# A change to a kernel

A Trainium2 kernel in raw Bass. Each change is traced through the code before it is run; then its result is given, and at the end why.

## The inputs

From the reference program:

~~~python
D_MODEL = 1024
BATCH = 1
SEQ = 256
DEPTH = 2
EPS = 1e-6
M_HEADS = 4
M_DH = D_MODEL // 8
M_W = M_HEADS * M_DH
M_CHUNK = 128
CONV_K = 4
B_HEADS = 8
B_DH = D_MODEL // 16
B_W = B_HEADS * B_DH
MOBA_BLOCK = 256
MOBA_TOPK = 3
MOBA_QCHUNK = 64
C_HEADS = 8
C_DH = D_MODEL // 16
C_VDH = 2 * C_DH
C_W = C_HEADS * C_VDH
C_QBLOCK = 128
PEER_HEADS = 8
PEER_NKEYS = 128
PEER_N = PEER_NKEYS * PEER_NKEYS
PEER_DK = 256
PEER_TOPK = 16
PEER_TOK_CHUNK = 128
IN_EVEN = 4 * M_W + 2 * M_HEADS + 3 * B_W
MIX_EVEN = M_W + B_W
IN_ODD = 4 * C_HEADS * C_DH + C_HEADS * C_VDH
N_EVEN = (DEPTH + 1) // 2
N_ODD = DEPTH // 2
DEPTH_2 = 1
HEAD_DIM = 64
MEM_LEN = 256
GRID_W = 64
NA_HEADS = D_MODEL // (2 * HEAD_DIM)
NA_WIN_ROWS = 8
NA_WIN_COLS = 16
DIL_PAIRS = ((128, 1), (512, 4), (2048, 16))
DIL_GROUPS = len(DIL_PAIRS)
DIL_HEADS_PER_GROUP = D_MODEL // (4 * HEAD_DIM)
DIL_HEADS = DIL_GROUPS * DIL_HEADS_PER_GROUP
DIL_BLOCK = 128
MEM_HEADS = 4
T5_BUCKETS = 32
T5_MAX_DIST = 1024
def setup_inputs(seed=0):
    out = dict(first_inputs(seed))
    for name, value in second_inputs(seed + 1).items():
        if name != "x":
            out[name + "_2"] = value
    return out
def setup_inputs(seed=0):
    import zlib
    import numpy as np
    out = dict(_drawn_inputs(seed))
    spreads = {}
    factors = {'norm_mix_g': 2.987,
     'ev_igate_b': 8.0,
     'ev_mnorm_g': 2.896,
     'ev_qn_g': 3.937,
     'ev_kn_g': 5.23,
     'od_qn_g': 4.071,
     'od_kn_g': 3.066,
     'g_mix_2': 2.908,
     'qk_gain_2': 3.791,
     't5_table_2': 3.173,
     'g_mem_2': 8.0,
     'b_r1_2': 50.44,
     'b_r2_2': 27.112,
     'od_onorm_g': 3.363,
     'na_rpb_2': 5.596,
     'g_ffn_2': 8.0}
    for name, (base, spread) in spreads.items():
        noise = np.random.default_rng([zlib.crc32(name.encode()), seed]).standard_normal(out[name].shape)
        drawn = base * np.exp(spread * noise) if base else spread * noise
        out[name] = jnp.asarray(drawn.astype(out[name].dtype))
    for name, factor in factors.items():
        out[name] = (out[name] * factor).astype(out[name].dtype)
    return out
~~~

## The kernel

This version passes the check below. Parts that the changes do not touch are left out, as marked.

~~~python
import math
from contextlib import ExitStack
import numpy as np
import concourse.bass as bass
from concourse import mybir
F32 = mybir.dt.float32
U32 = mybir.dt.uint32
ALU = mybir.AluOpType
ACT = mybir.ActivationFunctionType
AX = mybir.AxisListType
P = 128
D = 1024
S = 256
T = S // P
KT = D // P
# ... lines 16 to 23 left out
GRID_W, NA_KR, NA_KC = 64, 15, 31
# ... lines 25 to 43 left out
C_ID, C_DIST, C_MASKT, C_NAM, C_BLK, C_IOTA = 0, 128, 512, 768, 832, 960
# ... lines 45 to 49 left out
G_EVQ, G_EVK, G_ODQ, G_ODK, G_NAQ, G_NAK, G_DLQ, G_DLK, G_MMQ, G_MMK = range(10)
# ... lines 51 to 83 left out
def weight_stream():
# ... lines 85 to 95 left out
    def vec(n):
# ... lines 97 to 136 left out
def attention_segments(stage, v):
# ... lines 138 to 144 left out
        for i, (qt, kt, b, bias, val) in enumerate(parts):
            segs.append(dict(u=u, i=i, q=qt[b:b + 64, :], k=kt[b:b + 64, :], bias=bias, v=val, first=i == 0,
                             last=i == len(parts) - 1, keys=(P, S) if bias[0] == "alibi" else (S, S)))
    if stage == "moba":
        for h in range(B_HEADS):
            qt, base = head(8, h)
            kt, _ = head(12, h)
            bias = ("alibi", [dist[:, (1 - t) * P:(1 - t) * P + (t + 1) * P] for t in range(T)], -slope(h))
            unit(4 + h // 2, base, [(qt, kt, base, bias, (v["zn"], 1024 + 64 * h))])
    if stage == "block2":
        for h in range(NA_HEADS):
            qt, base = head(0, h)
            kt, _ = head(4, h)
            bias = ("add", [na_bias[:, h, (2 - 2 * t) * GRID_W:(2 - 2 * t) * GRID_W + S] for t in range(T)])
# ... lines 159 to 172 left out
def program(nc, a, out):
    ctx = ExitStack()
    with ctx:
        ctx.enter_context(nc.allow_non_contiguous_dma(reason="small parameter columns"))
        def sb(name, shape, dt=F32):
            return ctx.enter_context(nc.sbuf_tensor(name, shape, dt))
        def sem(name):
            return ctx.enter_context(nc.semaphore(name))
# ... lines 181 to 190 left out
        work = arena[:, 30720:32768]
# ... lines 192 to 195 left out
        gains = cst[:, C_GAIN:C_GAIN + 10]
# ... lines 197 to 205 left out
        eps = sb("eps", [P, 1])
# ... lines 207 to 212 left out
        ident = cst[:, C_ID:C_ID + P]
# ... lines 214 to 218 left out
        blk = cst[:, C_BLK:C_BLK + P]
# ... lines 220 to 237 left out
        def zt2(c):
            b, c = (zbuf, c) if c < 16 else (mod, c - 16)
            return b[:, c * S:(c + 2) * S]
        zn = zbuf[:, 4096:4096 + T * 1536].rearrange("p (t n) -> p t n", t=T)
        gp = ctx.enter_context(nc.psum_tensor("gp", [P, 2, 512], F32))
        sp_ = ctx.enter_context(nc.psum_tensor("scores", [P, 2, 512], F32))
        tp = ctx.enter_context(nc.psum_tensor("turned", [P, 2, 512], F32))
# ... lines 245 to 254 left out
        gemm_moved = sem("gemm_moved")
# ... lines 256 to 261 left out
        turn_moved = sem("turn_moved")
        qk_sq = sem("qk_sq")
        qk_sum = sem("qk_sum")
        qk_root = sem("qk_root")
        qk_inv = sem("qk_inv")
        qk_spread = sem("qk_spread")
        qk_done = sem("qk_done")
# ... lines 269 to 289 left out
        gates_c = sem("gates_c")
        mm_s = sem("ml_scores")
        mm_b = sem("ml_bcast")
        mm_arg = sem("ml_arg")
        mm_exp = sem("ml_exp")
        mm_p = sem("ml_p")
        mm_o = sem("ml_o")
        mm_read = sem("ml_read")
        em_ready = sem("em_ready")
        sig_done = sem("sig_done")
        hn_sq = sem("hn_sq")
        hn_rt = sem("hn_rt")
        keys_in = sem("keys_in")
        scale_ready = sem("scale_ready")
        keys_t = sem("keys_t")
# ... lines 305 to 354 left out
        mem_in = sem("mem_in")
# ... lines 356 to 386 left out
        phase_slots = {}
        for n, (name, _, _) in enumerate(slots):
            phase_slots.setdefault(name, []).append(n)
        vec_slots = phase_slots["vec"]
        turns_of = dict(ada=(2, 0, 3, 1), vec=(2, 3), lead=(0, 1), last=(2, 3, 1, 0))
        place, before, use, taken, held = [], [], [], {}, [0] * RING
# ... lines 393 to 416 left out
        def group_end(n):
            return group_of[n, len(slots[n][2]) - 1] + 1
        def slot_free(engine, n):
            if n in vec_slots:
                engine.wait_ge(acc_done, vec_slots.index(n) + 1)
            else:
                engine.wait_ge(gemm_done, group_end(n))
# ... lines 424 to 436 left out
        att = {s: attention_segments(s, views) for s in ("moba", "block2")}
        seg_base, unit_base, nsegs, nunits = {}, {}, 0, 0
        for s_name in ("moba", "block2"):
# ... lines 440 to 442 left out
        LAG = {"moba": 3, "block2": 5}
# ... lines 444 to 447 left out
        logits = {"moba": [work[:, CH * i:CH * (i + 1)] for i in range(4)],
                  "block2": [work[:, 0:3 * CH], flat_h[:, 0:3 * CH]]}
        turned_p = {"moba": [y[:, t, CH:2 * CH] for t in range(T)],
                    "block2": [work[:, 3 * CH:4 * CH], flat_h[:, 3 * CH:4 * CH]]}
        def logit(stage_name, sg, j, t):
            slots_ = logits[stage_name]
            if stage_name == "moba":
# ... lines 455 to 457 left out
        def unit_logits(stage_name, u, t=None):
            un = units_of(stage_name)[u]
            j = un["first"]
            if stage_name == "moba":
# ... lines 462 to 466 left out
        def score_bank(j):
            return (sp_, gp)[j // 2 % 2][:, j % 2, :]
        def units_of(stage_name):
            return att[stage_name][0]
        def logit_slots(stage_name):
            return 4 if stage_name == "moba" else 6
        QK = {"moba": [(8, G_EVQ), (10, G_EVQ), (12, G_EVK), (14, G_EVK)],
              "block2": [(0, G_NAQ), (2, G_NAQ), (4, G_NAK), (6, G_NAK), (8, G_DLQ), (10, G_DLQ), (12, G_DLQ),
# ... lines 475 to 480 stand in the diff
        for s_name in ("moba", "block2"):
            qk_base[s_name] = n
            qk_bank[s_name] = n // 4
            n += len(QK[s_name])
# ... lines 485 to 511 left out
        mo_sig = tk[:, 1536:2560].rearrange("p (t n) -> p t n", t=T)
# ... lines 513 to 571 left out
        def _(sync):
# ... lines 573 to 601 left out
            for n in range(2):
                held = len(slots) - RING + n
                sync.wait_ge(gemm_done, group_end(held))
# ... lines 605 to 650 left out
        def _(pool):
            own = [0]
            def link(ins):
                own[0] += 1
                ins.then_inc(pool_own, 1)
                pool.wait_ge(pool_own, own[0])
# ... lines 657 to 661 left out
            def divide_rows(stage_name):
                units, segs = att[stage_name]
                u0 = unit_base[stage_name]
                for i, sg in enumerate(segs):
# ... lines 666 to 669 left out
                    if sg["keys"][0] == S:
                        c0 = CH * (i % 6 % 3)
                        rows = logits[stage_name][i % 6 // 3][:, c0:c0 + CH].rearrange("p (t n) -> p t n", t=T)
                        pool.tensor_tensor(rows, rows, inv.unsqueeze(2).to_broadcast([P, T, S]), ALU.mult).then_inc(scale_ready, 1)
# ... lines 674 to 736 left out
        def _(pe):
            def project(name, part=slice(None), tile=None):
                for n in phase_slots[name][part]:
# ... lines 740 to 743 left out
                    for j, grp in enumerate(groups):
# ... lines 745 to 747 left out
                        if g >= 2:
                            pe.wait_ge(gemm_moved, g - 1)
                        bank = gp[:, g % 2, :]
                        if grp[0] == "part":
                            for kk in range(2):
                                for j in range(4):
                                    k = 2 * j + kk
                                    mm = pe.matmul(bank[32 * j:32 * (j + 1), :], cact[:, k:k + 1].to_broadcast([P, 32]), w[:, k, :],
                                                   start=kk == 0, stop=kk == 1, skip_group_check=True)
                        elif grp[0] == "quarters":
                            pe.wait_ge(gemm_moved, g)
                            m = grp[1]
                            pe.matmul(bank, quarter.to_broadcast([P, P]), ada_part[m % 2], start=True, stop=False)
                            mm = pe.matmul(bank, ident[0:24, m:m + 1].to_broadcast([24, P]), ada_b[:, :], start=False, stop=True)
                        elif grp[0] in ("sum", "row"):
                            i = vec_slots.index(n)
                            r = 32 * (grp[2] % 4)
                            pe.wait_ge(acc_done, i + 1)
                            if grp[0] == "sum":
                                mm = pe.matmul(bank, ones1[:, 0:1].to_broadcast([P, P]), weighed_w[i], start=True, stop=True)
                            else:
                                mm = pe.matmul(bank[r:r + 1, :], ones1[:, 0:1], weighed_w[i], start=True, stop=True)
                        elif grp[0] == "rows":
# ... lines 771 to 773 left out
                        elif grp[0] == "tile0":
# ... lines 775 to 778 left out
                        elif grp[0] == "rows2":
# ... lines 780 to 789 left out
            def keep_clock(name, n):
                pe.wait_ge(gemm_moved, last_group[name])
                for _ in range(n):
                    pe.matmul(gp[:, 0, :], ident, cst[:, 0:512], start=True, stop=True)
# ... lines 794 to 797 left out
            def turn_rows(rows, halves=2):
                for b in range(halves):
# ... lines 800 to 802 left out
                    for c in range(4):
                        k = 4 * b + c
                        mm = pe.transpose(tp[:, n % 2, c * P:(c + 1) * P], rows[:, k * P:(k + 1) * P], ident)
# ... lines 806 to 808 left out
                pe.wait_ge(h_ready, T * (n + 1))
                turn(h)
            def hT_ready():
                pe.wait_ge(turn_moved, turned[0])
# ... lines 813 to 819 stand in the diff
                if j == 0:
                    pe.wait_ge(qk_inv, qk_bank[stage_name] + b + 1)
                if i >= 2:
# ... lines 823 to 837 stand in the diff
                         (7, 0, (), (10, 11)), (7, 1, (), ())]
                for m, tile, sums, spreads in steps:
                    project("in2", slice(m, m + 1), tile=tile)
                    for i in sums:
                        head_sum("block2", i)
                    for i in spreads:
                        head_spread("block2", i)
            def attention(stage_name):
# ... lines 846 to 857 left out
                def turn_weights(i):
# ... lines 859 to 862 left out
                    for c in range(T):
                        for t in range(T):
                            if c * P < sg["keys"][t]:
                                mm = pe.transpose(tp[:, i % 2, c * S + t * P:c * S + (t + 1) * P],
                                                  logit(stage_name, sg, i, t)[:, c * P:(c + 1) * P], ident)
# ... lines 868 to 892 left out
            def gate_columns():
# ... lines 894 to 896 left out
                for c, row in enumerate((G_, EM_)):
                    for t in range(T):
                        mm = pe.transpose(tp[:, 0, 4 * (2 * c + t):4 * (2 * c + t) + 4], row[:, t * P:(t + 1) * P], ident[0:4, 0:4])
                mm.then_inc(gates_t, 1)
            def mlstm():
                pe.wait_ge(silu_done, 8)
                pe.wait_ge(gates_c, 1)
                def scores(hh):
# ... lines 905 to 908 left out
                    pe.matmul(tp[:, hh % 2, 0:S], ident[0:4, hh:hh + 1].to_broadcast([4, P]), NM_,
                              start=True, stop=True).then_inc(mm_b, 1)
                    pe.matmul(sp_[:, hh % 2, 0:S], k[:, 0:P], q, start=True, stop=True)
                    pe.matmul(sp_[:, hh % 2, S:S + P], k[:, P:S], q[:, P:S], start=True, stop=True).then_inc(mm_s, 1)
                scores(0)
# ... lines 914 to 919 stand in the diff
                    pt = ml_p[:, hh % 2, :]
                    o = op[:, hh % 2, :]
                    for rhs, c0, w in ((None, 0, P), (ones1, S, 1)):
                        for t in range(T):
                            for u in range(t + 1):
                                r = ones1[:, 0:1] if rhs is not None else zn[:, u, P * hh:P * (hh + 1)]
# ... lines 926 to 931 stand in the diff
                else:
                    pe.wait_ge(loaded, 16 * (NLOADS + 1))
                for c in range(2):
                    mm = pe.transpose(sp_[:, 1, c * P:(c + 1) * P], keys[:, c, :], ident)
# ... lines 936 to 965 left out
            def spread_ada(i):
# ... lines 967 to 970 left out
                pe.matmul(gp[:, i % 2, :], quarter[r:r + 1, :].to_broadcast([1, P]), ada_rows[r:r + 1, m // 4, :],
                          start=True, stop=True).then_inc(ada_spread, 1)
            def spread_columns():
                pe.wait_ge(ada_moved, 6)
                for m in range(4):
                    r = 32 * m
                    bank = (gp, tp)[m // 2][:, m % 2, :]
# ... lines 978 to 1021 left out
            def sum_squares(t, j):
                pe.wait_ge(d_sq, 4 * t + j + 1)
                pe.matmul(sp_[32 * j:32 * (j + 1), 0, :], blk[:, 48:80], soft[j % 2], start=True, stop=True).then_inc(d_sqsum, 1)
# ... lines 1025 to 1102 left out
            def memory_part(j, half):
                q = q_of(T, j)
                w = ring1[j].rearrange("p (k c) -> p k c", k=KT)
                if half == 0:
                    pe.wait_ge(w1_in[j], 16 * (q // 2 + 1))
                    pe.wait_ge(d_moved, q - 1)
                for k in range(KT):
                    if j == 0:
                        mm = pe.matmul(gp[:, j, half * S:(half + 1) * S], w[:, k, half * P:(half + 1) * P], hT[:, k, :],
                                       start=k == 0, stop=k == KT - 1)
                    else:
                        mm = pe.matmul(gp[:, j, half * S:(half + 1) * S], hT[:, k, half * P:(half + 1) * P], w[:, k, :],
                                       start=k == 0, stop=k == KT - 1)
                if half == 1:
                    mm.then_inc(d_mm, 1)
            def memory_rows():
# ... lines 1119 to 1122 left out
                for j in range(2):
                    for half in range(2):
                        rows_to(THIRD + 43 + 4 * j + 2 * half)
                        hT_ready()
                        memory_part(j, half)
# ... lines 1128 to 1133 left out
            keep_clock("ada", 6)
# ... lines 1135 to 1137 left out
            for g in range(DIL_GROUPS):
                mm = pe.matmul((tp if g < 2 else op)[0:DIL_HPG, g % 2, 0:TW], t5_tab[:, g * DIL_HPG:(g + 1) * DIL_HPG], t5_hot,
                               start=True, stop=True)
            mm.then_inc(t5_mm, 1)
            gates()
            for m in range(7):
                project("in0", slice(m, m + 1))
                if m == 1:
# ... lines 1146 to 1154 stand in the diff
            attention("moba")
            hT_ready()
            pe.wait_ge(o_read, 4)
            for t in range(T):
                project("out0", tile=t)
            project("vec", slice(14, 16))
# ... lines 1161 to 1164 left out
            for m in range(RING):
                project("wq0", slice(m, m + 1))
                if m == 0:
                    project("vec", slice(16, 18))
                pe.wait_ge(gemm_moved, group_of[phase_slots["wq0"][m], 0] + 1)
                score_first(m)
            project("vec", slice(18, 20))
# ... lines 1172 to 1177 left out
            keep_clock("wq0", 8)
# ... lines 1179 to 1182 left out
            pe.wait_ge(qk_done, qk_base["block2"] + len(QK["block2"]))
            pe.wait_ge(gemm_moved, last_group["in2"])
# ... lines 1185 to 1195 left out
            def expert(s0, i):
                e2 = s0 // 3
                for j in range(2):
                    pe.wait_ge(p_in[s0 + j], i * 16 + (pieces_in(s0 + j) + 16))
                    w = moe_slot[s0 + j].rearrange("p (k c) -> p k c", k=KT)
                    for b in range(2):
                        if not (isinstance(i, int) and e2 == 0):
                            pe.wait_ge(e_act, i * 4 + (2 * e2 + b - 1))
                        bank = (sp_ if j == 0 else gp)[:, b, :]
# ... lines 1205 to 1225 left out
            pe.matmul(tp[:, 0, N_EXP:2 * N_EXP], earlier, picked[:, 1, :], start=False, stop=True).then_inc(rank_done, 1)
            pe.wait_ge(over_ready, 1)
            pe.matmul(tp[:, 1, 0:1], all_ones, over[:, 0:1], start=True, stop=True).then_inc(over_sum, 1)
# ... lines 1229 to 1274 left out
            def turn_sel(p, before):
                pe.wait_ge(sel_ready, p + 1)
                for t in range(T):
                    if before:
                        pe.wait_ge(scat_read, p * 4 - (1 - t))
                    pe.transpose(tp[:, t, 0:P], selg[:, t, :], ident).then_inc(selt_done, 1)
# ... lines 1281 to 1324 left out
        def _(act):
            own = [0]
            def link(ins):
                own[0] += 1
                ins.then_inc(act_own, 1)
                act.wait_ge(act_own, own[0])
            def move(name, part=slice(None), tile=None):
                for n in phase_slots[name][part]:
                    for i, grp in enumerate(slots[n][2]):
                        if tile is not None and i != tile:
                            continue
                        g = group_of[n, i]
                        act.wait_ge(gemm_done, g + 1)
                        bank = gp[:, g % 2, :]
                        if grp[0] == "part":
                            dst = ada_part[grp[1] % 2]
                        elif grp[0] == "quarters":
                            dst = mod[:, grp[1] * CH:(grp[1] + 1) * CH]
                        elif grp[0] == "sum":
                            _, l, m = grp
                            dst = mod[:, m * CH:(m + 1) * CH] if m < 10 else g2[:, l, (m - 10) * CH:(m - 9) * CH]
                        elif grp[0] == "row":
                            r = 32 * (grp[2] % 4)
                            dst, bank = ada_rows[r:r + 1, grp[2] // 4, :], bank[r:r + 1, :]
                        elif grp[0] == "cols":
                            dst = zt2(grp[2])
                        elif grp[0] == "tile0":
                            dst = zbuf[:, grp[2] * S:(grp[2] + 4) * S].rearrange("p (c n) -> p c n", c=4)[:, :, 0:P]
                            bank = bank.rearrange("p (c n) -> p c n", c=4)
                        else:
                            buf, c0 = grp[2]
                            buf = zn if buf == "zn" else y
                            if grp[0] == "rows":
                                dst = buf[:, grp[1], c0:c0 + CH]
                            else:
                                dst = buf[:, :, c0:c0 + S]
                                bank = bank.rearrange("p (t n) -> p t n", t=T)
                        act.activation(dst, bank, ACT.Copy).then_inc(gemm_moved, 1)
# ... lines 1363 to 1366 left out
            def move_turned_rows(t, halves=2):
                for b in range(halves):
                    n = turned[0]
                    act.wait_ge(turn_done, n + 1)
                    act.activation(hT[:, 4 * b:4 * b + 4, t * P:(t + 1) * P],
                                   tp[:, n % 2, :].rearrange("p (c n) -> p c n", c=4), ACT.Copy).then_inc(turn_moved, 1)
                    turned[0] += 1
            def norm(n):
                act.wait_ge(sumsq, norm_count(n))
                act.activation(small[:, 62:64], small[:, 60:62], ACT.Sqrt).then_inc(rootd, 1)
            def head_square(stage_name, i):
                n0 = qk_base[stage_name]
                if i >= 2:
                    act.wait_ge(qk_sum, n0 + i - 1)
# ... lines 1381 to 1392 stand in the diff
                for m, tile, squares, bank in steps:
                    move("in2", slice(m, m + 1), tile=tile)
                    if squares:
                        act.wait_ge(gemm_moved, group_end(phase_slots["in2"][m]))
                    for i in squares:
                        head_square("block2", i)
                    if bank is not None:
                        head_root("block2", bank)
            def attention(stage_name):
# ... lines 1402 to 1405 left out
                for j in range(len(segs) + lag):
                    i = j - lag
                    if 0 <= i < len(segs):
# ... lines 1409 to 1413 left out
                        if q0:
                            act.activation(pt[:, 0:S], tp[:, i % 2, 0:S], ACT.Copy)
                            act.activation(pt[:, S + P:2 * S], tp[:, i % 2, S + P:2 * S], ACT.Copy).then_inc(t_moved, 1)
                        else:
                            act.activation(pt, tp[:, i % 2, :], ACT.Copy).then_inc(t_moved, 1)
                    if j < len(segs) and segs[j]["last"]:
                        u = segs[j]["u"]
                        act.wait_ge(m_done, u0 + u + 1)
                        for t in range(T):
                            lp = unit_logits(stage_name, u, t)
                            k = 2 * (u % 4) + t
                            ins = act.activation(lp, lp, ACT.Exp, bias=nmax[:, k:k + 1], accum_out=den[:, k:k + 1])
                        ins.then_inc(e_done, 1)
            def gates_in():
                act.wait_ge(gates_mm, 1)
                for part, (dst, c) in enumerate(((I_, 0), (F_, 1))):
                    ins = act.activation(dst, sp_[0:4, part, 0:S], ACT.Identity, bias=gate_b[:, c:c + 1])
                ins.then_inc(gates_f, 1)
            def gates_rest():
                act.wait_ge(gates_e, 1)
                link(act.activation(E_, A_, ACT.Exp, scale=-1.0))
                act.activation(E_, E_, ACT.Ln, bias=ones1[0:4, 0:1]).then_inc(gates_l, 1)
            def gates_out():
                act.wait_ge(gates_e, 2)
                act.activation(EM_, EM_, ACT.Exp, scale=-1.0).then_inc(em_ready, 1)
            def move_gates():
                act.wait_ge(gates_t, 1)
                act.activation(small[:, 0:16], tp[:, 0, 0:16], ACT.Copy).then_inc(gates_c, 1)
            def silu(c):
                act.wait_ge(conv_done, c + 1)
                act.activation(zt(c), work[:, (c % CONVS) * S:(c % CONVS + 1) * S], ACT.Silu).then_inc(silu_done, 1)
            def mlstm():
                act.wait_ge(gates_c, 1)
                for hh in range(M_HEADS):
                    act.wait_ge(mm_arg, hh + 1)
                    arg = ml_arg[:, hh % 2, :]
                    act.activation(arg[:, 0:S], arg[:, 0:S], ACT.Exp, bias=ml_cols[:, 0, 0, hh:hh + 1])
                    act.activation(arg[:, S:S + P], arg[:, S:S + P], ACT.Exp, bias=ml_cols[:, 0, 1, hh:hh + 1]).then_inc(mm_exp, 1)
                act.activation(mo_sig, zn[:, :, 512:1024], ACT.Sigmoid).then_inc(sig_done, 1)
                act.wait_ge(hn_sq, 1)
                act.activation(small[:, 32:40], small[:, 24:32], ACT.Sqrt).then_inc(hn_rt, 1)
# ... lines 1455 to 1470 left out
            def weigh_row(n):
# ... lines 1472 to 1479 left out
                act.activation(diag[:, n % DIAGS, :], ident, ACT.Copy, scale=coef[:, c:c + 1]).then_inc(diag_ready, 1)
# ... lines 1481 to 1486 left out
            def tile_root(n):
                act.wait_ge(d_sumsq, n + 1)
                act.activation(small[:, 21:22], small[:, 20:21], ACT.Sqrt).then_inc(d_root, 1)
            def first_layer_rows():
                for s in range(2, 110):
# ... lines 1492 to 1496 left out
                    if s >= 26 and (s - 26) % 4 == 0 and (s - 26) // 4 < 6:
                        i = (s - 26) // 4
                        act.wait_ge(ada_spread, i + 1)
                        act.activation(mod[:, (4 + i) * CH:(5 + i) * CH], gp[:, i % 2, :], ACT.Copy).then_inc(ada_moved, 1)
# ... lines 1501 to 1511 left out
            def move_turned_tile(t, first, shifted):
                for b in range(2):
                    act.wait_ge(d_turned, first + b + 1)
                    dst = hT[:, 4 * b:4 * b + 4, t * P:(t + 1) * P]
                    if not shifted:
                        act.activation(dst, tp[:, b, :].rearrange("p (c n) -> p c n", c=4), ACT.Copy).then_inc(d_hT, 1)
                        continue
                    act.wait_ge(modc_ready, 1)
                    for c in range(4):
                        k = 4 * b + c
                        ins = act.activation(dst[:, c, :], tp[:, b, c * P:(c + 1) * P], ACT.Identity,
                                             scale=modc[:, KT + k:KT + k + 1], bias=modc[:, k:k + 1])
# ... lines 1524 to 1547 left out
            def second_layer(t):
                base = SLOTS * (t + 1)
                for s in range(2, 110):
# ... lines 1551 to 1561 left out
                    if s == 27:
                        act.wait_ge(d_sqsum, 4 * t + 4)
                        act.activation(root64, sp_[:, 0, :], ACT.Sqrt, scale=1.0 / 64, bias=eps[:, 0:1]).then_inc(d_sqroot, 1)
                    if 40 <= s < 40 + 2 * C_HEADS and s % 2 == 0:
# ... lines 1566 to 1569 left out
                        for c in range(2):
                            k = 2 * (hh % 4) + c
                            part = soft[n % 3][:, c * S:c * S + nk]
                            ins = act.activation(part, part, ACT.Exp, bias=nmax[:, k:k + 1], accum_out=den[:, k:k + 1])
                        ins.then_inc(a_exp, 1)
                    if 42 <= s < 42 + 2 * C_HEADS and s % 2 == 0:
# ... lines 1576 to 1581 left out
                        act.activation(softT[hh % 2][:, 0:w], tp[:, hh % 2, 0:w], ACT.Copy).then_inc(a_moved, 1)
                    if s == 61:
                        act.wait_ge(d_ysq, t + 1)
                        act.activation(small[:, 0:8], small[:, 0:8], ACT.Sqrt).then_inc(d_yroot, 1)
# ... lines 1586 to 1599 left out
            def memory_rows():
# ... lines 1601 to 1607 left out
                act.activation(zt2(22), gp[:, 0, :], ACT.Copy).then_inc(d_moved, 1)
                rows_to(THIRD + 52)
                act.wait_ge(d_mm, q_of(T, 2))
                act.activation(memv, gp[:, 1, :].rearrange("p (t n) -> p t n", t=T), ACT.Copy).then_inc(d_moved, 1)
# ... lines 1612 to 1617 left out
            move("ada")
# ... lines 1619 to 1621 left out
            gates_rest()
            for m in range(7):
                move("in0", slice(m, m + 1))
                if m == 0:
# ... lines 1626 to 1639 stand in the diff
            tile_root(0)
            move("out0", tile=1)
            move("vec", slice(14, 16))
            move_turned_rows(0)
# ... lines 1644 to 1646 left out
            for m in range(RING):
                move("wq0", slice(m, m + 1))
                if m == 0:
                    move("vec", slice(16, 18))
                move_scores(0, 0, 2 * m)
            move("vec", slice(18, 20))
# ... lines 1653 to 1663 left out
            move("out2", tile=0)
            tile_root(4 + 2 * T)
            move("out2", tile=1)
# ... lines 1667 to 1681 left out
            def silu(p):
                act.wait_ge(p_used, p * PIECES + 8)
                act.activation(hid_rows, gp[:, 0, :], ACT.Silu).then_inc(up_silu, 1)
            def move_hidden(p):
                act.wait_ge(hid_turned, p + 1)
                act.activation(hid, gp[:, 0, :].rearrange("p (f n) -> p f n", f=4), ACT.Copy).then_inc(hid_moved, 1)
            def move_sel(p):
                for t in range(T):
                    act.wait_ge(selt_done, p * 2 + (t + 1))
                    act.activation(selT[:, t, :], tp[:, t, 0:P], ACT.Copy).then_inc(selt_moved, 1)
# ... lines 1692 to 1718 left out
        def _(v):
            own = [0]
            def link(ins):
                own[0] += 1
                ins.then_inc(dve, 1)
                v.wait_ge(dve, own[0])
# ... lines 1725 to 1747 left out
            def head_norms(stage_name):
                q = QK[stage_name]
                n0 = qk_base[stage_name]
                b0 = qk_bank[stage_name]
                for i, (c, g) in enumerate(q):
                    if i % 4 == 0:
                        b = i // 4
                        v.wait_ge(qk_root, b0 + b + 1)
                        v.reciprocal(norm_scale(b), norm_scale(b)).then_inc(qk_inv, 1)
                    v.wait_ge(qk_spread, n0 + i + 1)
                    v.scalar_tensor_tensor(out=zt2(c), in0=zt2(c), scalar=gains[:, g:g + 1], in1=tp[:, i % 2, :],
                                           op0=ALU.mult, op1=ALU.mult).then_inc(qk_done, 1)
            def attention(stage_name):
# ... lines 1761 to 1765 left out
                for j in range(len(segs) + lag + 2):
# ... lines 1767 to 1775 left out
                                ins = v.scalar_tensor_tensor(out=dst, in0=sg["bias"][1][t], scalar=sg["bias"][2], in1=sc,
                                                             op0=ALU.mult, op1=ALU.add)
                            elif sg["bias"][0] == "add":
                                ins = v.tensor_tensor(dst, sg["bias"][1][t], sc, ALU.add)
# ... lines 1780 to 1795 left out
                    if 0 <= i < len(segs) and segs[i]["last"]:
# ... lines 1797 to 1799 left out
                        v.reciprocal(d, d).then_inc(d_inv, 1)
# ... lines 1801 to 1806 left out
            def weigh(i):
# ... lines 1808 to 1811 left out
                if 4 <= i < 16 or i >= 18:
                    v.wait_ge(gemm_done, group_end(vec_slots[i - 4]))
                v.wait_ge(w_landed[place[n]], 16 * (use[n] + 1))
                link(v.tensor_scalar(acc, w[:, 0, :], cact[:, 0:1], None, ALU.mult))
                link(v.scalar_tensor_tensor(out=acc[0:24, :], in0=ada_b[:, :], scalar=ident[0:24, 12 * l + m:12 * l + m + 1],
# ... lines 1817 to 1822 left out
            def weigh_and_gate():
                def convolve(c):
                    acc = work[:, (c % CONVS) * S:(c % CONVS + 1) * S]
# ... lines 1826 to 1849 left out
                v.wait_ge(gemm_moved, group_end(phase_slots["in0"][0]))
# ... lines 1851 to 1854 left out
                v.wait_ge(gemm_moved, group_end(phase_slots["in0"][1]))
# ... lines 1856 to 1859 left out
            def mlstm():
                v.wait_ge(gates_c, 1)
                v.wait_ge(bias_w, 48)
                v.wait_ge(gemm_done, group_end(vec_slots[13]))
                def log_weights(hh):
                    arg = ml_arg[:, hh % 2, :]
                    v.wait_ge(mm_b, hh + 1)
# ... lines 1867 to 1872 stand in the diff
                    if hh + 1 < M_HEADS:
                        log_weights(hh + 1)
                    v.wait_ge(mm_exp, hh + 1)
                    v.wait_ge(mm_s, hh + 1)
# ... lines 1877 to 1883 left out
                    link(v.tensor_scalar(small[:, 52:54], o[:, S:S + 2], -1.0, None, ALU.mult))
                    link(v.tensor_tensor(d, small[:, 52:54], o[:, S:S + 2], ALU.max))
                    link(v.tensor_tensor(d, d, ml_cols[:, 1, :, hh], ALU.max))
                    link(v.reciprocal(d, d))
                    for t in range(T):
# ... lines 1889 to 1894 stand in the diff
                r = small[:, 32:40].rearrange("p (t h) -> p t h", t=T)
                v.wait_ge(sig_done, 1)
                v.wait_ge(mem_in, 16)
                for t in range(T):
                    link(v.tensor_tensor(yh[:, t], yh[:, t], r[:, t, :].unsqueeze(2).to_broadcast([P, M_HEADS, M_DH]), ALU.mult))
                    link(v.tensor_tensor(y[:, t, 0:512], y[:, t, 0:512], mnorm, ALU.mult))
                    link(v.tensor_tensor(y[:, t, 0:512], y[:, t, 0:512], mo_sig[:, t, :], ALU.mult))
            def rms_heads(yh, sq, c0, c1, nh, dh, n):
                for t in range(T):
                    link(v.tensor_tensor(sq[:, t], yh[:, t], yh[:, t], ALU.mult))
                    link(v.tensor_reduce(small[:, c0 + t * nh:c0 + (t + 1) * nh], sq[:, t], AX.X, ALU.add))
                v.tensor_scalar(small[:, c0:c0 + T * nh], small[:, c0:c0 + T * nh], 1.0 / dh, EPS, ALU.mult, ALU.add).then_inc(hn_sq, 1)
                v.wait_ge(hn_rt, n)
                link(v.reciprocal(small[:, c1:c1 + T * nh], small[:, c1:c1 + T * nh]))
            def first_residual(t):
                v.wait_ge(gemm_moved, group_of[phase_slots["out0"][-1], t] + 1)
# ... lines 1911 to 1913 left out
            def first_norm(t):
                v.wait_ge(d_root, t + 1)
                v.wait_ge(gvec_in, 16 * 2)
                link(v.reciprocal(small[:, 22:23], small[:, 21:22]))
# ... lines 1918 to 1923 left out
            def pick_round(rows, best, where, r):
                part = slice(8 * r, 8 * r + 8)
# ... lines 1926 to 1935 left out
            def topk(l, t, u, stage):
# ... lines 1937 to 1946 left out
                if stage == 2:
                    v.tensor_copy(topf, topi)
                    link(v.tensor_tensor(cand.rearrange("p (i j) -> p i j", i=TOPK),
                                         top[:, 0, :].unsqueeze(2).to_broadcast([P, TOPK, TOPK]),
                                         top[:, 1, :].unsqueeze(1).to_broadcast([P, TOPK, TOPK]), ALU.add))
# ... lines 1952 to 2051 left out
            def second_layer(t):
                base = SLOTS * (t + 1)
                for s in range(2, 109):
# ... lines 2055 to 2062 left out
                    if s == 28:
                        v.wait_ge(d_sqroot, t + 1)
                        v.reciprocal(root64, root64).then_inc(d_sqinv, 1)
# ... lines 2066 to 2084 left out
                    if s == 62:
# ... lines 2086 to 2088 left out
                        v.tensor_tensor(yh, yh, onorm.unsqueeze(1).to_broadcast([P, C_HEADS, P]), ALU.mult).then_inc(d_y, 1)
# ... lines 2090 to 2106 left out
            def last_norm(t):
                v.wait_ge(d_root, 4 + 2 * T + t + 1)
                v.wait_ge(gvec_in, 16 * 6)
                link(v.reciprocal(small[:, 22:23], small[:, 21:22]))
# ... lines 2111 to 2114 left out
            def mix2_norm(t):
                v.wait_ge(d_root, 2 + 2 * T + t + 1)
                v.wait_ge(gvec_in, 16 * 5)
                link(v.reciprocal(small[:, 22:23], small[:, 21:22]))
# ... lines 2119 to 2122 left out
            def memory_rows():
# ... lines 2124 to 2135 left out
                link(v.reciprocal(small[:, 58:60], small[:, 62:64]))
# ... lines 2137 to 2147 left out
            v.memset(eps[:], EPS)
            v.wait_ge(loaded, 16 * NLOADS)
            link(v.memset(ones1[:], 1.0))
            for g in (G_EVQ, G_ODQ, G_NAQ, G_DLQ, G_MMQ):
                link(v.tensor_scalar(gains[:, g:g + 1], gains[:, g:g + 1], 0.125, None, ALU.mult))
            v.wait_ge(gemm_moved, last_group["ada"])
# ... lines 2154 to 2156 left out
            for g in range(DIL_GROUPS):
                ins = v.tensor_tensor(t5_mask[:, g * TW:(g + 1) * TW], t5_mask[:, g * TW:(g + 1) * TW],
                                      (tp if g < 2 else op)[0:DIL_HPG, g % 2, 0:TW], ALU.add)
                link(ins)
            v.sem_inc(t5_sum, 1)
# ... lines 2162 to 2168 stand in the diff
                weigh(i)
            first_residual(0)
            sum_of_squares(0)
            v.wait_ge(lam_in, 32)
# ... lines 2173 to 2188 left out
            v.wait_ge(gemm_done, group_end(vec_slots[VECS - 1]))
# ... lines 2190 to 2198 left out
            for hh in range(NA_HEADS):
                nb = na_bias[:, hh, :].rearrange("p (j n) -> p j n", j=6)
                ins = v.tensor_tensor(nb, nb, na_mask.unsqueeze(1).to_broadcast([P, 6, GRID_W]), ALU.add)
            link(ins)
            head_norms("block2")
            attention("block2")
            v.sem_inc(y_ready, 1)
            for t in range(T):
                v.wait_ge(gemm_moved, group_of[phase_slots["out2"][-1], t] + 1)
# ... lines 2208 to 2297 left out
            def take_up(p):
                v.wait_ge(up_silu, p + 1)
                v.tensor_tensor(hid_rows, hid_rows, gp[:, 1, :], ALU.mult).then_inc(up_act, 1)
            def add_pair(p):
                for n in range(4):
# ... lines 2303 to 2305 left out
                    v.tensor_tensor(acc, acc, (op if apart else tp)[:, n % 2, :], ALU.add).then_inc(scat_read, 1)
# ... lines 2307 to 2313 left out
            v.tensor_copy(flag, tp[:, 1, 0:1]).then_inc(flag_ready, 1)
# ... lines 2315 to 2324 left out
            def expert(e2, i):
                for b in range(2):
# ... lines 2327 to 2330 left out
                    v.tensor_tensor(aT[:, 2 * b:2 * b + 2, :], uT[:, 2 * b:2 * b + 2, :],
                                    gp[:, b, :].rearrange("p (c n) -> p c n", c=2), ALU.mult).then_inc(e_act, 1)
# ... lines 2333 to 2400 left out
~~~

## The check

Each version is built for the chip and then run in the instruction-level simulator with its race detector on. The run must end, and the outputs must be finite and agree with the reference within bounds. A version can fail by a data race, a semaphore race, a deadlock, NaN or inf, wrong values, a read of memory that it has not written, or a refusal by the build. The simulator fills memory that was never written with NaN and refuses most reads of bytes that still belong to an earlier tile.

## Change 1, to the kernel above

~~~diff
--- before.py
+++ after.py
@@ -475,6 +475,10 @@
                          (14, G_DLK), (16, G_DLK), (18, G_DLK), (20, G_MMQ), (22, G_MMK)]}
         def norm_bank(b):
             return (sp_[:, 0, :], sp_[:, 1, :], op[:, 0, :])[b]
+        def sum_bank(stage_name, b):
+            return op[:, 1, :] if stage_name == "moba" else norm_bank(b)
+        def spread_bank(stage_name, i):
+            return (gp if stage_name == "moba" else tp)[:, i % 2, :]
         def norm_scale(b):
             return (work[:, 1024:1536], work[:, 1536:2048], work[:, 0:512])[b]
         qk_base, qk_bank, n = {}, {}, 0
@@ -813,7 +817,7 @@
             def head_sum(stage_name, i):
                 b, j = divmod(i, 4)
                 pe.wait_ge(qk_sq, qk_base[stage_name] + i + 1)
-                pe.matmul(norm_bank(b)[32 * j:32 * (j + 1), :], blk[:, 48:80], work[:, (i % 2) * 512:(i % 2) * 512 + 512],
+                pe.matmul(sum_bank(stage_name, b)[32 * j:32 * (j + 1), :], blk[:, 48:80], work[:, (i % 2) * 512:(i % 2) * 512 + 512],
                           start=True, stop=True).then_inc(qk_sum, 1)
             def head_spread(stage_name, i):
                 b, j = divmod(i, 4)
@@ -823,15 +827,9 @@
                     pe.wait_ge(qk_done, qk_base[stage_name] + i - 1)
                 for half in range(2):
                     r = 32 * j + 16 * half
-                    mm = pe.matmul(tp[64 * half:64 * (half + 1), i % 2, :], ident[:, r:r + 1].to_broadcast([P, 64]),
+                    mm = pe.matmul(spread_bank(stage_name, i)[64 * half:64 * (half + 1), :], ident[:, r:r + 1].to_broadcast([P, 64]),
                                    norm_scale(b), start=True, stop=True)
                 mm.then_inc(qk_spread, 1)
-            def head_sums(stage_name):
-                for i in range(len(QK[stage_name])):
-                    head_sum(stage_name, i)
-                keep_clock("in0", 3)
-                for i in range(len(QK[stage_name])):
-                    head_spread(stage_name, i)
             def project_and_norm():
                 steps = [(0, None, (), ()), (1, None, (0, 1), ()), (2, None, (2, 3), ()), (3, None, (4, 5), (0, 1)),
                          (4, None, (6, 7), (2, 3)), (5, None, (8, 9), (4, 5)), (6, 0, (10, 11), (6, 7)), (6, 1, (), (8, 9)),
@@ -914,6 +912,9 @@
                 for hh in range(M_HEADS):
                     if hh + 1 < M_HEADS:
                         scores(hh + 1)
+                    if hh == 0:
+                        pe.wait_ge(gemm_moved, group_end(vec_slots[13]))
+                        pe.wait_ge(qk_root, 1)
                     pe.wait_ge(mm_p, hh + 1)
                     if hh >= 2:
                         pe.wait_ge(mm_read, hh - 1)
@@ -926,6 +927,7 @@
                                 mm = pe.matmul(o[:, c0 + t * w:c0 + (t + 1) * w], pt[:, (t + u) * P:(t + u + 1) * P], r,
                                                start=u == 0, stop=u == t)
                     mm.then_inc(mm_o, 1)
+                    head_spread("moba", hh)
             def turn_keys(l):
                 if l == 0:
                     pe.wait_ge(keys_in, 16)
@@ -1146,9 +1148,10 @@
                     gate_columns()
                 if m:
                     project("vec", slice(2 * m - 2, 2 * m))
+            for i in range(len(QK["moba"])):
+                head_sum("moba", i)
             project("vec", slice(12, 14))
             mlstm()
-            head_sums("moba")
             pe.wait_ge(qk_done, len(QK["moba"]))
             turn(y, 1)
             pe.wait_ge(gemm_moved, group_end(vec_slots[13]))
@@ -1381,12 +1384,7 @@
                 act.activation(work[:, (i % 2) * 512:(i % 2) * 512 + 512], zt2(QK[stage_name][i][0]), ACT.Square).then_inc(qk_sq, 1)
             def head_root(stage_name, b):
                 act.wait_ge(qk_sum, qk_base[stage_name] + 4 * b + 4)
-                act.activation(norm_scale(b), norm_bank(b), ACT.Sqrt, scale=1.0 / 64, bias=eps[:, 0:1]).then_inc(qk_root, 1)
-            def head_norms(stage_name):
-                for i in range(len(QK[stage_name])):
-                    head_square(stage_name, i)
-                    if i % 4 == 3:
-                        head_root(stage_name, i // 4)
+                act.activation(norm_scale(b), sum_bank(stage_name, b), ACT.Sqrt, scale=1.0 / 64, bias=eps[:, 0:1]).then_inc(qk_root, 1)
             def move_and_norm():
                 steps = [(0, None, (0, 1), None), (1, None, (2, 3), None), (2, None, (4, 5), 0), (3, None, (6, 7), None),
                          (4, None, (8, 9), 1), (5, None, (10, 11), None), (6, 0, (), 2), (6, 1, (), None), (7, None, (), None)]
@@ -1626,14 +1624,19 @@
                     gates_out()
                 if m == 1:
                     move_gates()
-                if m:
+                if m == 6:
+                    act.wait_ge(gemm_moved, group_end(phase_slots["in0"][6]))
+                    for i in range(len(QK["moba"])):
+                        head_square("moba", i)
+                    head_root("moba", 0)
+                    move("vec", slice(10, 12))
+                elif m:
                     move("vec", slice(2 * m - 2, 2 * m))
                 if m in (1, 2):
                     for c in range(4 * m - 4, 4 * m):
                         silu(c)
             move("vec", slice(12, 14))
             mlstm()
-            head_norms("moba")
             move_turned(1)
             attention("moba")
             move("out0", tile=0)
@@ -1867,6 +1870,8 @@
                     v.tensor_tensor(arg[:, 0:S], maskT, tp[:, hh % 2, 0:S], ALU.add)
                     v.tensor_tensor(arg[:, S:S + P], maskT[:, 0:P], tp[:, hh % 2, P:S], ALU.add).then_inc(mm_arg, 1)
                 log_weights(0)
+                v.wait_ge(qk_root, 1)
+                v.reciprocal(norm_scale(0), norm_scale(0)).then_inc(qk_inv, 1)
                 for hh in range(M_HEADS):
                     arg = ml_arg[:, hh % 2, :]
                     pt = ml_p[:, hh % 2, :]
@@ -1889,6 +1894,10 @@
                         ins = v.tensor_scalar(y[:, t, P * hh:P * (hh + 1)], o[:, t * P:(t + 1) * P], d[:, t:t + 1], None, ALU.mult)
                         link(ins)
                     v.sem_inc(mm_read, 1)
+                    c, g = QK["moba"][hh]
+                    v.wait_ge(qk_spread, hh + 1)
+                    v.scalar_tensor_tensor(out=zt2(c), in0=zt2(c), scalar=gains[:, g:g + 1], in1=spread_bank("moba", hh),
+                                           op0=ALU.mult, op1=ALU.mult).then_inc(qk_done, 1)
                 yh = y[:, :, 0:512].rearrange("p t (h n) -> p t h n", h=M_HEADS)
                 sq = h[:, :, 0:512].rearrange("p t (h n) -> p t h n", h=M_HEADS)
                 rms_heads(yh, sq, 24, 32, M_HEADS, M_DH, 1)
@@ -2162,7 +2171,6 @@
             weigh_and_gate()
             v.wait_ge(gemm_moved, last_group["in0"])
             mlstm()
-            head_norms("moba")
             attention("moba")
             v.sem_inc(y_ready, 1)
             for i in range(14, 16):
~~~

### Trace

1. The hunks in order.
 - Helpers: `sum_bank` gives `op[:, 1, :]` for moba and `norm_bank(b)` otherwise. `spread_bank` gives `gp` for moba and `tp` otherwise.
 - PE `head_sum` and `head_spread`: outputs go through these helpers. `head_sums`, with its `keep_clock("in0", 3)`, is removed.
 - PE `mlstm`: at `hh == 0`, waits on `gemm_moved` and `qk_root`; after each `mm_o`, `head_spread("moba", hh)`.
 - PE main: four `head_sum` calls before `project("vec", slice(12, 14))`; the old call is gone.
 - ACT: `head_root` reads `sum_bank`; `head_norms` is removed. At `m == 6`, a wait, four squares and the root precede `move("vec", slice(10, 12))`.
 - DVE `mlstm`: reciprocal of `norm_scale(0)` after `log_weights(0)`, and one in-place `zt2(c)` product per `hh`. The main call of `head_norms("moba")` is removed.

2. Counts. `QK["moba"]` has four entries, so i = 0..3, b = 0 and j = i. The moba bases are 0, as `pe.wait_ge(qk_done, len(QK["moba"]))` also needs. Moba gives 4 `qk_sq`, 4 `qk_sum`, 1 `qk_root`, 1 `qk_inv`, 4 `qk_spread` and 4 `qk_done`, the same totals as before. Block2 therefore keeps base 4 and bank base 1. For block2 both helpers return the old banks, and its DVE `head_norms` still reads `tp[:, i % 2, :]`. The counts agree.

3. Can the ACT squares block PE before `qk_sum` arrives? Call the last group of `in0[6]` number G-1. ACT moves it and waits for `gemm_moved` >= G, its own earlier increments. PE's vec 10 is group G and waits for G-1; vec 11 is group G+1 and waits for G. Both waits are met with neither vec moved. Each is one "sum" or "row" group, and its `acc_done` comes from DVE, which does not depend on the squares in the printed lines. PE then reaches `head_sum(0)`. ACT issues squares 0 and 1; square 2 waits `qk_sum` >= 1, square 3 waits >= 2, the root waits >= 4. PE sums wait `qk_sq` 1, 2, 3, 4. The sequence advances. Group numbering is in left-out lines; the bank waits in `project` fit only issue order. Only then does ACT move vec 10 and 11, and PE's vec 12 (group G+2) waits for G+1. No cycle.

4. Does the `mlstm` handshake close? PE runs scores(0) and scores(1), then waits for vec 13 to be moved; ACT does `move("vec", slice(12, 14))` before its `mlstm`. `qk_root` is already 1. DVE passes `gemm_done` for vec 13 because PE projected it before `mlstm`. DVE then does `log_weights(0)` (`mm_b` 1), passes `qk_root` and sets `qk_inv` to 1. At hh = 0 it does `log_weights(1)` (`mm_b` 2, already issued), then raises `mm_p`; PE does the o product, raises `mm_o`, and `head_spread(0)` finds `qk_inv` 1. DVE finishes rows, raises `mm_read`, then waits `qk_spread` 1.
 At hh = 2 PE waits `mm_read` >= 1, and `head_spread(2)` waits `qk_done` >= 1, which DVE gave at hh = 0. At hh = 3 the waits are `mm_read` >= 2 and `qk_done` >= 2. DVE's `qk_spread` 4 follows. No wait points forward in a loop.

5. Is `op` bank 1 free for the sums? The t5 product uses `op` with g = 2, so bank 0. The sums for j = 0..3 cover all 128 partitions and 512 columns, each with `start=True` on its own quadrant, which the Trainium skill's PSUM page treats as independent zero regions. ACT reads after `qk_sum` 4. The hh = 1 output rewrites bank 1: could it meet ACT's read? `pe.wait_ge(qk_root, 1)` at hh = 0 stands before it. The hh = 0 output uses bank 0 and is also after that wait. Closed.

6. Is `gp` free for the spreads? The last earlier writers are vec 12 and 13. `pe.wait_ge(gemm_moved, group_end(vec_slots[13]))` holds PE until ACT has read both banks. Spread 0 takes bank 0, spread 1 bank 1, spread 2 bank 0 after DVE's product 0, spread 3 bank 1 after product 1. The next `gp` writers are attention scores with j = 2 and 3, or later projections; PE first passes `qk_done` >= 4. In `sp_` and `tp` the previous users are the mlstm scores and broadcasts; DVE has read these before `mm_p` 4, which PE waits for. The removed `head_sums` also took `keep_clock`, which waited on `gemm_moved` and then wrote `gp` bank 0 as warm-up. The PE-to-DVE bank rule is satisfied.

7. Does the earlier use of `work` collide? Squares write columns 0..1023, the root writes 1024..1535. Convolution results are there before. ACT's `silu(0..7)` waits `conv_done` up to 8, so DVE's convolution writes are complete. ACT's own silu reads come before its wait for `gemm_moved` at the end of `in0[6]`, raised by later ACT instructions on a strict FIFO. Square 2 over square 0's buffer waits `qk_sum` 1, so PE has read it. DVE later writes moba logits over `work`; it first waited `qk_spread` 4, after PE's last read of `norm_scale(0)`. The places of `ml_arg`, `ml_p` and `weighed_w` are in left-out lines; an overlap with `work` would be a race. No printed line shows one.

8. Are the operands written before they are read? The squares read `zt2(8)`, (10), (12) and (14), moved by ACT from in0 groups; the `gemm_moved` wait covers them. `eps` is set by DVE's first memset, well before the convolutions that ACT waits on through `conv_done`. `gains` is scaled under `link`. DVE writes `zt2(c)` after `qk_root` and `qk_spread`, so all four ACT squares are over. Does mlstm read these chunks? `silu` makes chunks 0..7, and `QK["moba"]` starts at 8; the q and k picks are left out, but the value side is `zn`. Two-chunk products at 8, 10, 12, 14 end at 15, before `zn` at column 4096 = 16 · 256. No overlap.

9. Legality. The DVE product has one PSUM input (`in1` in `gp`), an SBUF `in0`, a pointer scalar and an SBUF output, all from partition 0. The Trainium skill's PSUM page allows one PSUM tensor input. The matmul outputs at partitions 0 and 64, or 32·j, are within one bank and are the same shapes as before. The reciprocal is separated from its reader by `qk_inv`, and DVE itself does not read that buffer. Neighbours: the product follows `sem_inc(mm_read)` and touches neither y nor small; the following `link` operations share nothing with it. The attention that reads the normed chunks is PE, behind `qk_done` 4.

10. Weighing. No fault is found in the printed lines. The riskiest new access is the mlstm output at hh = 1 into `op` bank 1, where the head sums sat; `pe.wait_ge(qk_root, 1)` closes it. Next is the spread into `gp`, closed by the wait on vec 13. The remaining doubt is the unseen placement of the mlstm buffers against `work`. The forecast is that the version passes.

Verdict before the run: it passes the check (chance of passing: 84 in 100).

### Result

The version failed with a data race.

~~~text
RaceCondition: Single-core race (core 0)
WRITE(y) without proper synchronization with prior op READ(y) which is PE instruction #324, but this WRITE is only synchronized with PE instructions through #323.
Prior Instruction I-3115 :  PE Matmult wait:S[turn_moved]>=3 out=[dt.float32@turned_set:[[1024, 128], [1, 128]]] in=[dt.float32@cst_set:[[1501, 128], [1, 128]], dt.float32@y_set:[[2048, 128], [1, 128]]] start_tensor_calc=True stop_tensor_calc=True is_transpose=True tile_size=(128, 128) tile_position=(0, 0) 
Current Instruction I-13113 : DVE TensorTensor wait:S[mem_in]>=16 out=[dt.float32@y_set:[[2048, 128], [1, 512]]] in=[dt.float32@y_set:[[2048, 128], [1, 512]], dt.float32@small_set+32:[[64, 128], [1, 4], [0, 128]]] op=AluOpType.mult  update:S[dve]++1
~~~

## Trying a fix

DVE's in-place multiply of `y` columns 0..511 by `r`, at the end of `mlstm` after `mem_in` >= 16, races with PE transpose #324, which reads `y`; DVE is synchronized with PE only through #323. The transpose fits `turn(y, 1)`, whose printed guard is `pe.wait_ge(qk_done, len(QK["moba"]))`. Before the change, `head_norms` followed `mlstm` on DVE, so `qk_done` 4 also meant that the linked multiplies of `y` were complete. The product added inside the `hh` loop raises 4 at `hh` = 3, before `rms_heads` and the three multiplies per `t`. PE can then turn unfinished rows. A repair must order the turn after those writes. Holding only the fourth product until after them restores the old meaning of `qk_done` 4, also for any left-out waiter. An extra count on `mm_read` would protect only PE's printed wait.

~~~diff
--- before.py
+++ after.py
@@ -1870,4 +1870,9 @@
                     v.tensor_tensor(arg[:, 0:S], maskT, tp[:, hh % 2, 0:S], ALU.add)
                     v.tensor_tensor(arg[:, S:S + P], maskT[:, 0:P], tp[:, hh % 2, P:S], ALU.add).then_inc(mm_arg, 1)
+                def scale_head(hh):
+                    c, g = QK["moba"][hh]
+                    v.wait_ge(qk_spread, hh + 1)
+                    v.scalar_tensor_tensor(out=zt2(c), in0=zt2(c), scalar=gains[:, g:g + 1], in1=spread_bank("moba", hh),
+                                           op0=ALU.mult, op1=ALU.mult).then_inc(qk_done, 1)
                 log_weights(0)
                 v.wait_ge(qk_root, 1)
@@ -1895,8 +1900,6 @@
                         link(ins)
                     v.sem_inc(mm_read, 1)
-                    c, g = QK["moba"][hh]
-                    v.wait_ge(qk_spread, hh + 1)
-                    v.scalar_tensor_tensor(out=zt2(c), in0=zt2(c), scalar=gains[:, g:g + 1], in1=spread_bank("moba", hh),
-                                           op0=ALU.mult, op1=ALU.mult).then_inc(qk_done, 1)
+                    if hh + 1 < M_HEADS:
+                        scale_head(hh)
                 yh = y[:, :, 0:512].rearrange("p t (h n) -> p t h n", h=M_HEADS)
                 sq = h[:, :, 0:512].rearrange("p t (h n) -> p t h n", h=M_HEADS)
@@ -1909,4 +1912,5 @@
                     link(v.tensor_tensor(y[:, t, 0:512], y[:, t, 0:512], mnorm, ALU.mult))
                     link(v.tensor_tensor(y[:, t, 0:512], y[:, t, 0:512], mo_sig[:, t, :], ALU.mult))
+                scale_head(M_HEADS - 1)
             def rms_heads(yh, sq, c0, c1, nh, dh, n):
                 for t in range(T):
~~~

Every multiply of `y` is linked, so the fourth product is issued after they complete and PE's wait for `qk_done` 4 covers them. The total stays four. `head_spread(3)` needs only `qk_done` 2, and nothing printed between it and the end of `mlstm` needs 4, so no cycle appears. `gp` bank 1 stays unused by PE until that wait. The remaining risk is a second early access hidden in left-out attention or load lines, which looks small. Chance of passing: 88 in 100.

The patched version passed the check.

The run confirms that holding back the fourth product closes the race and that no second fault shows; the patched version was not run on a chip. It cures the fault: `qk_done` 4 again follows the linked `y` multiplies. It gives up the overlap of that product alone with the end of `mlstm`; three stay in the loop. A separate count raised after the last multiply, with a PE wait before `turn(y, 1)`, could keep all four there.

## Why change 1 failed

Rule: a count orders only what precedes its increment. This comes from the code, and the reported pair bears it out. The body of `turn` is left out; that the reported transpose belongs to `turn(y, 1)` is read from its input `y`, its output in `tp` and the place of the call. What protected the transpose before the change was DVE's program order: `head_norms("moba")` ran after the whole of `mlstm()`, whose last writes are each held by `link`.

A chip could be harmed: engines run unsynchronised by the Trainium skill's overview, so PE could transpose rows without norm and gate.

The trace in hindsight. The finding and forecast of step 10 were wrong. Step 6 used "PE first passes `qk_done` >= 4" only to free `gp`, and step 9 looked at the attention behind `qk_done` 4 but not at `turn(y, 1)`, which stands right after that wait. Step 9 says that the `link` operations after the product "share nothing with it". That holds for the product's operands, yet the moved increment also had the duty of publishing those `y` writes.

No step listed what the old `qk_done` 4 ordered. The printed code showed it: the removed DVE call `head_norms("moba")` followed `mlstm()`, and the last lines of `mlstm` write `y[:, t, 0:512]` after the loop that received the increment.

To carry over. When an increment moves earlier on its engine, list every read and write that used to precede it and now follows it. For each consumer that relies on that count, directly or through another engine, and touches the same bytes or, in PSUM, the same bank and quadrant, check that another wait or a barrier covers those accesses.
